# A change to a kernel

A Trainium2 kernel in raw Bass. Each change is traced through the code before it is run; then its result is given, and at the end why.

## The inputs

From the reference program:

~~~python
D_MODEL = 1024
BATCH = 1
SEQ = 256
DEPTH = 2
CHUNK = 64
MEM_LEN = 256
EPS = 1e-6
ROPE_THETA = 10000.0
MIX_WIDTH = D_MODEL // 2
A_HEAD_DIM = 64
A_HEADS = MIX_WIDTH // A_HEAD_DIM
A_KV_HEADS = A_HEADS // 4
A_WINDOW = 128
A_WIN_CHUNKS = A_WINDOW // CHUNK
B_BLOCK = 128
B_GROUPS = 4
B_GROUP_DIM = MIX_WIDTH // B_GROUPS
C_GROUPS = 8
C_CONV = 3
N_BRANCH = 3
X_HEADS = 4
X_HEAD_DIM = D_MODEL // X_HEADS
N_GROUPS = 4
EXPERTS_PER_GROUP = 8
N_EXPERTS = N_GROUPS * EXPERTS_PER_GROUP
TOP_K = 2
EXPERT_FF = D_MODEL // 2
MOE_BLOCK = 128
IN_WIDTHS = (A_HEADS * A_HEAD_DIM, A_KV_HEADS * A_HEAD_DIM, A_KV_HEADS * A_HEAD_DIM,
             MIX_WIDTH, MIX_WIDTH, MIX_WIDTH, MIX_WIDTH, MIX_WIDTH, N_BRANCH * D_MODEL)
IN_TOTAL = (A_HEADS + 2 * A_KV_HEADS) * A_HEAD_DIM + 5 * MIX_WIDTH + N_BRANCH * D_MODEL
kernel_name = 'hybrid_chunk_causal_swa_gmlp_shortconv_hmoe'
_drawn_inputs = setup_inputs
def setup_inputs(seed: int = 0) -> dict:
    key = jax.random.key(seed)
    ks = jax.random.split(key, 27)
    L, D = DEPTH, D_MODEL
    def nrm(k, shape, scale):
        return jax.random.normal(k, shape, jnp.float32) * scale
    return {
        'x': nrm(ks[0], (BATCH, SEQ, D), 1.0),
        'mem': nrm(ks[1], (BATCH, MEM_LEN, D), 1.0),
        'positions': jnp.broadcast_to(jnp.arange(SEQ, dtype=jnp.int32), (BATCH, SEQ)),
        'mix_norm': 1.0 + nrm(ks[2], (L, D), 0.05),
        'w_in': nrm(ks[3], (L, D, IN_TOTAL), D ** -0.5),
        'b_gate': nrm(ks[4], (L, N_BRANCH * D), 0.1),
        'attn_sinks': nrm(ks[5], (L, A_HEADS), 0.5),
        'gmlp_ln_g': 1.0 + nrm(ks[6], (L, MIX_WIDTH), 0.05),
        'gmlp_ln_b': nrm(ks[7], (L, MIX_WIDTH), 0.02),
        'gmlp_w_s': nrm(ks[8], (L, B_GROUPS, B_BLOCK, B_BLOCK), B_BLOCK ** -0.5),
        'gmlp_b_s': 1.0 + nrm(ks[9], (L, B_GROUPS, B_BLOCK), 0.1),
        'conv_w': nrm(ks[10], (L, C_CONV, MIX_WIDTH), C_CONV ** -0.5),
        'w_branch': nrm(ks[11], (L, N_BRANCH, MIX_WIDTH, D), MIX_WIDTH ** -0.5),
        'w_out': nrm(ks[12], (L, D, D), D ** -0.5),
        'xattn_norm': 1.0 + nrm(ks[13], (L, D), 0.05),
        'mem_norm': 1.0 + nrm(ks[14], (L, D), 0.05),
        'w_xq': nrm(ks[15], (L, D, D), D ** -0.5),
        'w_xkv': nrm(ks[16], (L, D, 2 * D), D ** -0.5),
        'w_xo': nrm(ks[17], (L, D, D), D ** -0.5),
        'ffn_norm': 1.0 + nrm(ks[18], (L, D), 0.05),
        'w_router_group': nrm(ks[19], (L, D, N_GROUPS), D ** -0.5),
        'b_router_group': nrm(ks[20], (L, N_GROUPS), 0.01),
        'w_router_expert': nrm(ks[21], (L, D, N_EXPERTS), D ** -0.5),
        'b_router_expert': nrm(ks[22], (L, N_EXPERTS), 0.01),
        'w_expert_in': nrm(ks[23], (L, N_EXPERTS, D, 2 * EXPERT_FF), D ** -0.5),
        'w_expert_out': nrm(ks[24], (L, N_EXPERTS, EXPERT_FF, D), EXPERT_FF ** -0.5),
        'final_norm': 1.0 + nrm(ks[25], (D,), 0.05),
    }
def setup_inputs(seed=0):
    import zlib
    import numpy as np
    out = dict(_drawn_inputs(seed))
    spreads = {}
    factors = {'attn_sinks': 8.0,
     'xattn_norm': 3.108,
     'mem_norm': 3.115,
     'b_router_expert': 2.929,
     'b_router_group': 3.493}
    for name, (base, spread) in spreads.items():
        noise = np.random.default_rng([zlib.crc32(name.encode()), seed]).standard_normal(out[name].shape)
        drawn = base * np.exp(spread * noise) if base else spread * noise
        out[name] = __import__('jax').numpy.asarray(drawn.astype(out[name].dtype))
    for name, factor in factors.items():
        out[name] = (out[name] * factor).astype(out[name].dtype)
    return out
~~~

## The kernel

This version passes the check below. Parts that the changes do not touch are left out, as marked.

~~~python
from contextlib import ExitStack
import numpy as np
import concourse.bass as bass
from concourse import mybir
F32 = mybir.dt.float32
F32R = mybir.dt.float32r
I32 = mybir.dt.int32
ALU = mybir.AluOpType
ACT = mybir.ActivationFunctionType
AX = mybir.AxisListType
P = 128
D = 1024
T = 256
L = 2
KC = D // P
TB = T // P
MW = 512
MC = MW // P
NE = 32
NG = 4
EPG = NE // NG
SL = 32
XB = (2 * T) // SL - 1
EPS = 1e-6
NEG = -1e30
R = 6
UNIT = 4096
SPARE = (3, 3)
EI = 8
# ... lines 30 to 36 stand in the diff
             + ["wo0", "wo1", "xq0", "xq1", "xo0", "xo1"])
def plan_units():
    number, first_expert, pieces, at = {}, [], [], 0
    for layer in range(L):
        names = [(layer, n) for n in (KV_UNITS if layer == 0 else []) + MIX_UNITS]
        for key in names:
            number[key] = at
# ... lines 44 to 52 left out
MIX_JOBS = ([("q", 2), ("k", 1), ("v", 1), ("u", 2), ("rot", 4), ("vg", 2), ("ws", 1), ("s", 4),
             ("cx", 2), ("cb", 2), ("pt", 4), ("cc", 2), ("pv", 2), ("mixed", 2)]
            + [(f"{n}{i}{h}", 2) for h in range(2) for i in range(3) for n in ("gate", "br")]
            + [("wo", 4), ("norm1", 1), ("xq", 2), ("xs", 2), ("xq", 2, 2), ("xpt", 2), ("xs", 2, 2), ("xpv", 2),
               ("xpt", 2, 2), ("xpv", 2, 2), ("xo", 3), ("htok", 2), ("xo", 1, 3), ("htok", 2, 2), ("router", 1)])
KV_JOBS = [("xk", 4), ("xv", 4)]
KV_LOAD_BEHIND = (15, 36, 54, 72)
KV_CAST_IN = (7, 13, 19, 25)
KV_PIECE_IN = (8, 9, 14, 15, 20, 21, 26, 27)
def plan_jobs():
    def jobs(layer, table):
        return [(layer, row[0], i + (row[2] if len(row) > 2 else 0)) for row in table for i in range(row[1])]
# ... lines 65 to 74 stand in the diff
        bank = 6 if early else bank_of.get(key[1], at % 8)
        if isinstance(bank, tuple):
            bank = bank[key[2]]
        if bank is None:
            bank, held = key[2], 4
        elif key[1] == "norm0":
            held = 0
        if key[1] not in bank_of and bank < held:
            bank = held
        plan[key] = [bank, 0, used[bank]]
        used[bank] += 1
        at = bank + 1
    ended = []
    for n, key in enumerate(order):
        if key[1] == "norm0" and key[0] > 0:
            ended += [(key[0] - 1, "moe", i) for i in range(4)]
        if key[1] != "moe":
# ... lines 92 to 95 left out
JOB = plan_jobs()
def jobs_before(layer, name, bank):
    keys = list(JOB)
    return sum(JOB[key][0] == bank for key in keys[:keys.index((layer, name, 0))])
def piece_job(layer, unit, half):
    if unit == "kv":
        return JOB[layer, "v", 0]
    if unit[:2] in ("xk", "xv", "wo", "xq", "xo"):
        return JOB[layer, unit[:2], 2 * int(unit[2]) + half]
    return JOB[layer, unit, half]
def trunk(nc, A, out):
    with ExitStack() as ctx:
        def sb(name, shape, dt=F32):
            return ctx.enter_context(nc.sbuf_tensor(name, shape, dt))
        def sem(name):
            return ctx.enter_context(nc.semaphore(name))
# ... lines 112 to 123 left out
        psum = ctx.enter_context(nc.psum_tensor("banks", [P, 8, 512], F32))
        cst = sb("cst", [P, C_END])
        ones = sb("ones", [P, P])
# ... lines 127 to 130 left out
        rbias = sb("rbias", [P, L, NG + NE])
# ... lines 132 to 139 left out
        wr = sb("wr", [P, KC, NG + NE])
# ... lines 141 to 143 left out
        tabi = sb("tabi", [1, 2 * 16 + 1], I32)
        zero = sb("zero", [P, P])
        mhat_dram = nc.dram_tensor("mhat", (P, KC * T), F32).ap()
        kv_dram = nc.dram_tensor("kv", (L, 2, P, KC * T), F32).ap()
        ident = cst[:, C_ID:C_ID + P]
        tri = cst[:, C_TRI:C_TRI + P]
        rotm = cst[:, C_ROT:C_ROT + P]
# ... lines 151 to 157 stand in the diff
            if len(shape) == 2:
                v = v.rearrange("p (a b) -> p a b", b=shape[1])
            if len(shape) == 3:
                v = v.rearrange("p (a b c) -> p a b c", b=shape[1], c=shape[2])
            return v
        def region(at, *shape):
            n = int(np.prod(shape))
            assert at + n <= AW, (at, n)
            return shaped(arena[:, at:at + n], shape)
        def over(name, base, at, *shape, dt=F32R):
            v = nc.alloc_sbuf_tensor_at(name, [P, int(np.prod(shape))], dt, offset=base + 4 * at)
# ... lines 169 to 171 left out
        htok_hi = over("htok_hi", hhi_at, 0, TB, D)
        htok_lo = over("htok_lo", arena_at, 0, TB, D)
# ... lines 174 to 181 left out
        v_made = region(0, TB, D)
        mem_raw = region(6528, TB, D)
        x_raw = region(8576, TB, D)
# ... lines 185 to 219 left out
        xTe = region(2048, KC, EI * SL)
# ... lines 221 to 223 left out
        rt = region(8660, 22, NE)
        place = region(9370, TB, NE)
        wtok = region(9434, TB, NE)
        mask = region(9498, TB, NE)
        tab = region(9562, 64)
# ... lines 229 to 243 left out
        bank_free = [sem(f"bank_free{i}") for i in range(8)]
        S = {n: sem(n) for n in (
            "acc_ready", "units_used", "act_step", "dve_step", "pool_step", "x_loaded", "mem_loaded", "cst_loaded", "small_loaded", "rows_loaded",
            "ws_loaded", "ln_loaded", "wr_loaded", "x_ready", "mem_ready", "sq_ready", "sum_ready", "std_ready", "h_full", "h_high", "h_ready",
            "vec_ready", "angles", "rope_ready", "qraw_ready", "qk_ready", "v_ready", "gelu_ready", "ln_std", "ln_var", "vn_ready",
            "ws_ready", "ws_masked", "s_shifted", "s_exped", "prob_ready", "probT_ready", "c_ready", "y_full", "y_high", "y_ready",
            "sig_ready", "sig_used", "merged_full", "merged_high", "merged_ready", "kv_made", "k_made", "k_stored", "v_stored", "kv_loaded",
# ... lines 251 to 254 left out
        def moe_sems(tag):
            return {n: sem(f"{n}_{tag}") for n in (
# ... lines 257 to 276 left out
        def job_begin(pe, layer, name, i=0):
            bank, _, before = JOB[layer, name, i]
            if before:
                pe.wait_ge(bank_free[bank], before)
            return psum[:, bank, :]
        def job_wait(eng, layer, name, i=0):
            bank, ready, _ = JOB[layer, name, i]
            eng.wait_ge(S["acc_ready"], ready)
            return psum[:, bank, :]
        def free(layer, name, i=0):
            return bank_free[JOB[layer, name, i][0]]
        block = ctx.enter_context(nc.Block())
        @block.sync
        def _(sp):
# ... lines 291 to 319 left out
            def load_dense(layer, name):
# ... lines 321 to 323 left out
                _, kc, n = src.shape
# ... lines 325 to 330 left out
            for layer in range(L):
# ... lines 332 to 341 left out
                def expert_unit(place, e, x, loaded):
                    src = w1[bass.ds(e, 1), x] if x < 2 else w2[bass.ds(e, 1)]
                    sp.dma_start(place, src.squeeze(0)).then_inc(loaded, 16)
# ... lines 345 to 374 left out
                else:
                    with sp.Fori(0, TURNS - 1) as turn:
                        for n in range(head + R, head + R + 3 * EI):
                            _, slot = expert_place(layer, n)
                            sp.wait_ge(S["units_used"], turn * (3 * EI) + (3 * NE * layer + n - R + 1))
# ... lines 380 to 386 left out
                sp.sem_inc(X["used"], 1)
                sp.wait_ge(S["table_ready"], layer + 1)
                count = sp.value_load(tabi[0:1, 32:33], min_val=0, max_val=XB)
# ... lines 390 to 397 left out
                sp.wait_ge(X["used"], count + 1)
                for x in range(3) if layer + 1 < L else []:
                    sp.sem_inc(slot_loaded[(u1 + x) % R], 16)
# ... lines 401 to 406 left out
        def _(pool):
            pool.memset(ones[:, :], 1.0).then_inc(S["pool_step"], 1)
        @block.scalar
        def _(act):
            steps = [0]
            def link(ins):
                steps[0] += 1
                ins.then_inc(S["act_step"], 1)
                act.wait_ge(S["act_step"], steps[0])
            def post(ins, stage):
                link(ins)
                act.sem_inc(S[stage], 1)
# ... lines 419 to 439 left out
            act.dma_start(cst[:, :], A["cst"]).then_inc(S["cst_loaded"], 16)
# ... lines 441 to 445 left out
            act.dma_start(posrow[:, :], A["positions"].broadcast_to([P, T])).then_inc(S["small_loaded"], 16)
            act.dma_start(sinks[:, :, :], A["attn_sinks"].unsqueeze(0).broadcast_to([P, L, 8])).then_inc(S["small_loaded"], 16)
            act.dma_start(rbias[:, :, 0:NG], A["b_router_group"].unsqueeze(0).broadcast_to([P, L, NG])).then_inc(S["small_loaded"], 16)
            act.dma_start(rbias[:, :, NG:], A["b_router_expert"].unsqueeze(0).broadcast_to([P, L, NE])).then_inc(S["small_loaded"], 16)
            two = lambda acc: acc.rearrange("p (c t) -> p c t", c=2)
            def evac(layer, name, i, dst, signal, func=None, view=two):
                src = view(job_wait(act, layer, name, i))
                post(act.copy(dst, src) if func is None else act.activation(dst, src, func), signal)
                act.sem_inc(free(layer, name, i), 1)
            def root(no, layer, name):
                acc = job_wait(act, layer, name)
                post(act.activation(std, acc[:, 0:T], ACT.Sqrt, bias=small[:, 95:96], scale=1.0 / D), "std_ready")
                act.sem_inc(free(layer, name), 1)
            n_norm, n_x = [0], [0]
            def token_roots(layer):
                for j in range(4):
                    acc = job_wait(act, layer, "htok", j)
# ... lines 463 to 489 left out
            def v_part(i):
                acc = two(job_wait(act, 0, "xv", i))
# ... lines 492 to 494 left out
                act.sem_inc(free(0, "xv", i), 1)
# ... lines 496 to 498 left out
            memory_high(0, lambda k: two(job_wait(act, 0, "mem", k // 2))[:, k % 2, :], m_hi)
# ... lines 500 to 509 left out
            acc = job_wait(act, 0, "memnorm")
            post(act.copy(mem_rstd, acc[:, 0:T]), "mem_rstd_ready")
            act.sem_inc(free(0, "memnorm"), 1)
# ... lines 513 to 537 left out
            for layer in range(L):
# ... lines 539 to 544 left out
                act.dma_start(lnt[:, 0, :], A["gmlp_ln_g"][layer:layer + 1].broadcast_to([P, MW])).then_inc(S["ln_loaded"], 16)
                act.dma_start(lnt[:, 1, :], A["gmlp_ln_b"][layer:layer + 1].broadcast_to([P, MW])).then_inc(S["ln_loaded"], 16)
                act.dma_start(bs[0:1, :], A["gmlp_b_s"][layer].rearrange("g i -> (g i)").unsqueeze(0)).then_inc(S["ln_loaded"], 16)
# ... lines 548 to 550 left out
                act.dma_start(wr[:, :, 0:NG], A["w_router_group"][layer].rearrange("(k p) n -> p k n", p=P)).then_inc(S["wr_loaded"], 16)
                act.dma_start(wr[:, :, NG:], A["w_router_expert"][layer].rearrange("(k p) n -> p k n", p=P)).then_inc(S["wr_loaded"], 16)
# ... lines 553 to 587 left out
                for i in range(2):
                    acc = job_wait(act, layer, "pv", i)
# ... lines 590 to 598 left out
                for h in range(2):
                    for i in range(3):
                        for j in range(2):
                            split_to(layer, f"gate{i}{h}", j)
                            acc = job_wait(act, layer, f"gate{i}{h}", j)
# ... lines 604 to 609 left out
                            act.sem_inc(free(layer, f"gate{i}{h}", j), 1)
                            act.sem_inc(S["sig_ready"], 1)
# ... lines 612 to 614 left out
                act.wait_ge(S["acc_ready"], JOB[layer, "gate21", 1][1])
# ... lines 616 to 621 left out
                act.wait_ge(S["acc_ready"], JOB[layer, "br21", 1][1])
# ... lines 623 to 634 left out
                def turned(i):
                    hp, tb = i // 2, i % 2
                    acc = job_wait(act, layer, "xpt", i)
# ... lines 638 to 640 left out
                    act.sem_inc(free(layer, "xpt", i), 1)
                    act.sem_inc(S["xprobT_ready"], 1)
# ... lines 643 to 655 left out
                for i in range(4):
# ... lines 657 to 659 left out
                    acc = job_wait(act, layer, "xpv", i)
# ... lines 661 to 666 left out
                for j in range(4):
                    half, tb = j // 2, j % 2
                    acc = job_wait(act, layer, "htok", j)
                    post(act.activation(htok_hi[:, tb, half * 512:half * 512 + 512].rearrange("t (k p) -> t k p", k=4),
                                        acc.rearrange("t (p k) -> t k p", k=4), ACT.Copy, scale=rstd_tok[:, tb:tb + 1]), "htok_high")
                def router_exps():
                    act.wait_ge(S["r_shift"], layer + 1)
                    link(act.activation(rt[:, 20, 0:8], rt[:, 20, 0:8], ACT.Exp))
                    post(act.activation(rt[:, 21, 0:2], rt[:, 21, 0:2], ACT.Exp), "r_exp")
                    link(act.activation(small[:, 58:59], small[:, 95:96], ACT.Silu))
                router_exps()
                def next_kv(n):
# ... lines 679 to 684 left out
                    if n in KV_PIECE_IN:
# ... lines 686 to 692 left out
                        if kind == 0:
                            act.dma_start(kv_dram[layer + 1, 0][:, i * 512:(i + 1) * 512], stage).then_inc(stored, 16)
                        else:
                            act.dma_start(kv_dram[layer + 1, 1].rearrange("p (t d) -> p t d", t=TB)[:, :, i * 256:(i + 1) * 256],
                                          two(stage)).then_inc(stored, 16)
                act.wait_ge(S["gff_loaded"], 32)
                def experts(Q, turn, ne, after=lambda e: None):
# ... lines 700 to 706 stand in the diff
                        act.activation(sg, psum[:, 4, (e % 2) * T:(e % 2) * T + P], ACT.Silu).then_inc(Q["silu_ready"], 1)
                        act.wait_ge(Q["swt_turned"], n0 + (e + 1))
                        act.copy(swt[:, e, :], psum[:, 7, 0:T]).then_inc(Q["swt_ready"], 1)
                        after(e)
                base = layer * TURNS
                if layer + 1 < L:
                    for turn in range(TURNS):
                        experts(main_sems, base + turn, EI, lambda e: next_kv(turn * EI + e))
                else:
                    experts(main_sems, base, EI)
                    with act.Fori(base + 1, base + TURNS) as turn:
                        experts(main_sems, turn, EI)
                act.wait_ge(S["table_ready"], layer + 1)
                count = act.value_load(tabi[0:1, 32:33], min_val=0, max_val=XB)
                with act.If(count > 0):
                    with act.Fori(0, count) as k:
# ... lines 723 to 727 left out
        def _(dve):
            steps = [0]
            def link(ins):
                steps[0] += 1
                ins.then_inc(S["dve_step"], 1)
                dve.wait_ge(S["dve_step"], steps[0])
            def post(ins, stage):
                link(ins)
                dve.sem_inc(S[stage], 1)
# ... lines 737 to 744 left out
            def bc(v, n):
                return v.unsqueeze(2).broadcast_to([P, v.shape[1], n])
# ... lines 747 to 756 left out
            def norm(col, layer, split_low):
# ... lines 758 to 760 left out
                for i in range(5):
# ... lines 762 to 766 left out
                    if split_low and i:
                        n_high[0] += 1
                        dve.wait_ge(S["h_high"], n_high[0])
                        part = slice(2 * i - 2, 2 * i)
# ... lines 771 to 776 left out
            for i in range(2):
                acc = job_wait(dve, 0, "vec", i)
                post(dve.tensor_copy(vec[:, i, :], acc[:, 0:ROWS]), "vec_ready")
                dve.sem_inc(free(0, "vec", i), 1)
            def k_part(i):
                acc = two(job_wait(dve, 0, "xk", i))
                post(dve.tensor_tensor(k_made[:, 2 * i:2 * i + 2, :], acc, mem_rstd.unsqueeze(1).broadcast_to([P, 2, T]),
                                       ALU.mult), "k_made")
                dve.sem_inc(free(0, "xk", i), 1)
            memory_low(0, lambda k: two(job_wait(dve, 0, "mem", k // 2))[:, k % 2, :], m_hi, m_lo)
# ... lines 787 to 799 left out
            for i in range(4):
                dve.wait_ge(S["mem_ready"], i + 1)
                part = mem_T[:, 2 * i:2 * i + 2, :]
# ... lines 803 to 827 left out
            def add_x(layer, name, i):
                acc = job_wait(dve, layer, name, i)
                dst = xT[:, 2 * i:2 * i + 2, :]
                post(dve.tensor_tensor(dst, dst, two(acc), ALU.add), "x_ready")
                dve.sem_inc(free(layer, name, i), 1)
            for layer in range(L):
# ... lines 834 to 850 left out
                for i in range(3):
                    acc = two(job_wait(dve, layer, "rot", i))
                    link(dve.tensor_tensor(tmp, acc, sin2, ALU.mult))
                    dve.sem_inc(free(layer, "rot", i), 1)
# ... lines 855 to 859 left out
                    else:
                        swapped = job_wait(dve, layer, "rot", 3)
                        link(dve.tensor_tensor(kraw[:, 0, :], kraw[:, 0, :], cosT[:, :], ALU.mult))
                        link(dve.tensor_tensor(kraw[:, 1, :], swapped[:, 0:T], cosT[:, :], ALU.mult))
                        dve.sem_inc(free(layer, "rot", 3), 1)
# ... lines 865 to 868 left out
                    dve.sem_inc(S["qk_ready"], 1)
# ... lines 870 to 873 left out
                for i in range(4):
                    g, p = i // 2, i % 2
                    acc = job_wait(dve, layer, "s", i).rearrange("p (h k) -> p h k", h=4)
# ... lines 877 to 883 left out
                    dve.sem_inc(free(layer, "s", i), 1)
                    dve.sem_inc(S["s_shifted"], 1)
# ... lines 886 to 909 left out
                job_wait(dve, layer, "pt", 3)
                link(dve.memset(z[:, :, 0:2], 0.0))
                for i in range(2):
                    split_to(layer, "cc", i)
                    dve.wait_ge(S["c_ready"], 4 * layer + 2)
                    acc = job_wait(dve, layer, "cc", i)
                    link(dve.tensor_tensor(z[:, 2 * i:2 * i + 2, 2:T + 2], cx[:, 2 * i:2 * i + 2, :], two(acc), ALU.mult))
                    dve.sem_inc(free(layer, "cc", i), 1)
                for i in range(2):
                    dve.wait_ge(S["y_high"], 4 * layer + i + 1)
                    acc = job_wait(dve, layer, "pv", i)
                    post(dve.tensor_tensor(ya_lo[:, 2 * i:2 * i + 2, :], two(acc), ya_hi[:, 2 * i:2 * i + 2, :].bitcast(F32),
                                           ALU.subtract), "y_ready")
                    dve.sem_inc(free(layer, "pv", i), 1)
# ... lines 924 to 930 left out
                for tb in range(TB):
                    acc = job_wait(dve, layer, "mixed", tb)
                    link(dve.tensor_tensor(uT[:, :, tb * P:(tb + 1) * P], uT[:, :, tb * P:(tb + 1) * P],
                                           acc.rearrange("p (g i) -> p g i", g=4), ALU.mult))
                    dve.sem_inc(free(layer, "mixed", tb), 1)
                dve.sem_inc(S["y_full"], 1)
# ... lines 937 to 944 left out
                def merged_part(i):
                    dve.wait_ge(S["merged_high"], 4 * layer + i + 1)
                    part = slice(2 * i, 2 * i + 2)
                    post(dve.tensor_tensor(merged_lo[:, part, :], merged[:, part, :], h_hi[:, part, :].bitcast(F32),
                                           ALU.subtract), "merged_ready")
                for h in range(2):
                    for i in range(3):
                        for j in range(2):
                            split_to(layer, f"gate{i}{h}", j)
                        for j in range(2):
# ... lines 955 to 961 left out
                            acc = job_wait(dve, layer, f"br{i}{h}", j)
# ... lines 963 to 970 left out
                            dve.sem_inc(free(layer, f"br{i}{h}", j), 1)
                            dve.sem_inc(S["sig_used"], 1)
                            if i == 2:
                                dve.sem_inc(S["merged_full"], 1)
# ... lines 975 to 985 left out
                def shift(i):
                    acc = job_wait(dve, layer, "xs", i).rearrange("p (h k) -> p h k", h=2)
# ... lines 988 to 992 left out
                    dve.sem_inc(free(layer, "xs", i), 1)
                    dve.sem_inc(S["xs_shifted"], 1)
# ... lines 995 to 1000 left out
                def o_part(i):
                    dve.wait_ge(S["o_high"], 4 * layer + i + 1)
                    acc = job_wait(dve, layer, "xpv", i)
                    part = slice(2 * i, 2 * i + 2)
                    post(dve.tensor_tensor(o_lo[:, part, :], two(acc), h_hi[:, part, :].bitcast(F32), ALU.subtract), "o_ready")
                    dve.sem_inc(free(layer, "xpv", i), 1)
# ... lines 1007 to 1028 left out
                acc = job_wait(dve, layer, "router")
                for tb in range(TB):
                    link(dve.scalar_tensor_tensor(logit[:, tb, :], acc[:, tb * (NG + NE):(tb + 1) * (NG + NE)], rstd_tok[:, tb:tb + 1],
                                                  rbias[:, layer, :], ALU.mult, ALU.add))
                dve.sem_inc(free(layer, "router"), 1)
                gm, ge, gi = rt[:, 0, 0:2], rt[:, 1, 0:8].rearrange("p (t n) -> p t n", t=2), rt[:, 2, 0:2]
                ex = rt[:, 20, 0:8].rearrange("p (t n) -> p t n", t=2)
                gl, el = logit[:, :, 0:NG], logit[:, :, NG:]
                def first_max(values, n, best, onehot, where):
                    io = iota[:, 0:n].unsqueeze(1).broadcast_to([P, TB, n])
                    link(dve.tensor_reduce(best, values, AX.X, ALU.max))
                    link(dve.tensor_tensor(onehot, values, bc(best, n), ALU.is_lt))
                    link(dve.scalar_tensor_tensor(onehot, onehot, 1000.0, io, ALU.mult, ALU.add))
                    link(dve.tensor_reduce(where, onehot, AX.X, ALU.min))
                    link(dve.tensor_tensor(onehot, io, bc(where, n), ALU.is_equal))
                first_max(gl, NG, gm, ge, gi)
                lem = rt[:, 4:6, :]
                oh1, oh2 = rt[:, 6:8, :], rt[:, 8:10, :]
                t1, t2, wi = rt[:, 10, 0:2], rt[:, 11, 0:2], rt[:, 12, 0:2]
                off = rt[:, 13, 0:8].rearrange("p (t n) -> p t n", t=2)
                link(dve.tensor_scalar(off, ge, -NEG, NEG, ALU.mult, ALU.add))
                link(dve.tensor_tensor(lem.rearrange("p t (g e) -> p t g e", g=NG), el.rearrange("p t (g e) -> p t g e", g=NG),
                                       off.unsqueeze(3).broadcast_to([P, TB, NG, EPG]), ALU.add))
                first_max(lem, NE, t1, oh1, wi)
                link(dve.scalar_tensor_tensor(lem, oh1, 2 * NEG, lem, ALU.mult, ALU.add))
                first_max(lem, NE, t2, oh2, wi)
                post(dve.tensor_tensor(mask[:, :, :], oh1, oh2, ALU.add), "mask_ready")
                def token_low(j):
                    half, tb = j // 2, j % 2
                    part = lambda v: v[:, tb, half * 512:half * 512 + 512].rearrange("t (k p) -> t k p", k=4)
                    dve.wait_ge(S["htok_high"], 4 * layer + j + 1)
                    acc = job_wait(dve, layer, "htok", j)
# ... lines 1061 to 1068 stand in the diff
                    if n in KV_CAST_IN:
                        split_to(layer + 1, KV_UNITS[KV_CAST_IN.index(n)], 1, ahead=0)
                acc = job_wait(dve, layer, "place")
# ... lines 1072 to 1079 stand in the diff
                    dve.wait_ge(Q["sel_used"], turn + 1)
                    build()
                    for e in range(ne):
                        dve.wait_ge(Q["silu_ready"], n0 + (e + 1))
                        dve.tensor_tensor(hh, sg, psum[:, 4, (e % 2) * T + P:(e % 2) * T + T], ALU.mult).then_inc(Q["hid_ready"], 1)
                        dve.wait_ge(Q["hid_ready"], n0 + (e + 1))
                        dve.transpose(hhT.rearrange("p (k s) -> p k s", k=4),
                                      hh.rearrange("p (r k) -> p k r", k=4)).then_inc(Q["hidT_ready"], 1)
                        dve.wait_ge(Q["y_done"], n0 + (e + 1))
                        dve.tensor_copy(ysb, psum[:, 5, 0:T]).then_inc(Q["y_copied"], 1)
# ... lines 1090 to 1099 stand in the diff
                    link(dve.tensor_scalar(w1, rt[:, 21, 0:2], 1.0, None, ALU.add))
                    link(dve.tensor_tensor(w1, w1, gs, ALU.mult))
                    link(dve.reciprocal(w1, w1))
                    link(dve.tensor_tensor(w2, w1, rt[:, 21, 0:2], ALU.mult))
                    link(dve.tensor_tensor(oh1, oh1, bc(w1, NE), ALU.mult))
                    link(dve.tensor_tensor(oh2, oh2, bc(w2, NE), ALU.mult))
                    link(dve.tensor_tensor(wtok[:, :, :], oh1, oh2, ALU.add))
# ... lines 1107 to 1113 stand in the diff
                                              ALU.is_equal).then_inc(Q["sel_ready"], 1)
                        before()
                        for tb in range(TB):
                            dve.wait_ge(Q["sel_ready"], turn * 4 + (tb * 2 + tb + 2 - tb * 2))
                            four = selw[:, tb].rearrange("p e (j s) -> p e j s", j=4)
                            w = wtok[:, tb, bass.ds(at, EI)].unsqueeze(2).unsqueeze(3).broadcast_to([P, EI, 4, SL])
                            dve.tensor_tensor(four, w, sel[:, tb].bitcast(F32).unsqueeze(2).broadcast_to([P, EI, 4, SL]),
                                              ALU.mult).then_inc(Q["sel_ready"], 1)
                        between()
                    experts(main_sems, turn, EI, build, after)
                def extra_blocks():
                    link(dve.tensor_reduce(tab[0:NE, 8:9], tab[0:NE, 0:7], AX.X, ALU.add))
                    dve.sem_inc(S["extra_ready"], 1)
                def spans():
                    acc = job_wait(dve, layer, "start")
                    link(dve.tensor_copy(tab[0:NE, 9:10], acc[0:NE, T:T + 1]))
                    dve.sem_inc(free(layer, "start"), 1)
                    link(dve.tensor_tensor(tab[0:NE, 10:11], tab[0:NE, 9:10], tab[0:NE, 8:9], ALU.add))
                    link(dve.tensor_scalar(tab[0:NE, 32:48], iota[0:NE, 0:16], tab[0:NE, 9:10], None, ALU.is_ge))
                    link(dve.tensor_scalar(tab[0:NE, 48:64], iota[0:NE, 0:16], tab[0:NE, 10:11], None, ALU.is_lt))
                    link(dve.tensor_tensor(tab[0:NE, 48:64], tab[0:NE, 48:64], tab[0:NE, 32:48], ALU.mult))
                    link(dve.tensor_scalar(tab[0:NE, 16:32], iota[0:NE, 0:16], tab[0:NE, 9:10], 1.0, ALU.subtract, ALU.add))
                    link(dve.tensor_tensor(tab[0:NE, 16:32], tab[0:NE, 16:32], tab[0:NE, 48:64], ALU.mult))
                    link(dve.tensor_scalar(tab[0:NE, 0:8], iota[0:NE, 0:8], 0.0, None, ALU.mult))
                    link(dve.tensor_scalar(tab[0:NE, 32:48], tab[0:NE, 48:64], idx[0:NE], None, ALU.mult))
                    dve.sem_inc(S["span_ready"], 1)
                def table():
                    acc = job_wait(dve, layer, "table")
                    link(dve.tensor_copy(tabi[0:1, 0:33], acc[0:1, T:T + 33]))
                    dve.sem_inc(free(layer, "table"), 1)
                    dve.sem_inc(S["table_ready"], 1)
                def first_turn_jobs(e):
                    if e < 2:
                        (spans, table)[e]()
# ... lines 1148 to 1150 left out
                if layer + 1 < L:
                    for turn in range(1, TURNS):
                        main_turn(base + turn, after=lambda e: next_kv(turn * EI + e))
                else:
                    with dve.Fori(base + 1, base + TURNS) as turn:
                        main_turn(turn)
                count = dve.value_load(tabi[0:1, 32:33], min_val=0, max_val=XB)
                with dve.If(count > 0):
                    with dve.Fori(0, count) as k:
                        e = dve.value_load(tabi[0:1, bass.ds(k, 1)], min_val=0, max_val=NE - 1)
                        b = dve.value_load(tabi[0:1, bass.ds(k + 16, 1)], min_val=0, max_val=7)
                        def build():
# ... lines 1163 to 1169 stand in the diff
                                w = wtok[:, tb, bass.ds(e, 1)].unsqueeze(2).broadcast_to([P, 4, SL])
                                dve.tensor_tensor(four, w, sel[:, tb, 0:1, :].bitcast(F32).broadcast_to([P, 4, SL]), ALU.mult).then_inc(Q["sel_ready"], 1)
                        experts(extra_sems[layer], k, 1, build)
                if layer + 1 < L:
                    split_to(layer + 1, "q", 0, ahead=0)
                for i in range(4):
                    add_x(layer, "moe", i)
# ... lines 1177 to 1183 left out
        def _(pe):
            def done(ins):
                ins.then_inc(S["acc_ready"], 1)
            def turn_in(name, src, loaded):
                pe.wait_ge(S[loaded], 16)
                for i in range(4):
                    acc = job_begin(pe, 0, name, i)
                    for c in range(2):
                        for tb in range(TB):
                            d = (2 * i + c) * P
                            ins = pe.transpose(acc[:, c * T + tb * P:c * T + (tb + 1) * P], src[:, tb, d:d + P], ident)
                    done(ins)
            n_norm = [0]
            def norm(layer, name):
                acc = job_begin(pe, layer, name)
                for i in range(4):
                    pe.wait_ge(S["sum_ready"], 4 * n_norm[0] + i + 1)
                    ins = pe.matmul(acc[:, 0:T], ones[:, :], hT[:, 2 * i, :], start=i == 0, stop=i == 3)
# ... lines 1202 to 1224 left out
            def dense_by_parts(layer, unit, job, x, waits, i0=0):
                w, acc = {}, {}
                for part, half in ((0, 0), (1, 0), (0, 1), (1, 1), (2, 0), (2, 1), (3, 0), (3, 1)):
                    if half == 0:
                        waits(part)
# ... lines 1230 to 1272 left out
            for layer in range(L):
# ... lines 1274 to 1396 left out
                dense_by_parts(layer, "xo0", "xo", o, lambda i: pe.wait_ge(S["o_ready"], 4 * layer + i + 1))
                def x_part(i):
                    pe.wait_ge(S["x_ready"], 4 + 12 * layer + 4 + i + 1)
                def turn_x(i):
                    for tb in range(TB):
                        acc = tok_acc[2 * (i // 2) + tb]
                        for k in (2 * i, 2 * i + 1):
                            ins = pe.transpose(acc[:, (k % 4) * P:(k % 4 + 1) * P], xT[:, k, tb * P:(tb + 1) * P], ident)
                        if i % 2:
                            done(ins)
                def route(i):
                    for k in (2 * i, 2 * i + 1):
                        for tb in range(TB):
                            ins = pe.matmul(router_acc[:, tb * (NG + NE):(tb + 1) * (NG + NE)], xT[:, k, tb * P:(tb + 1) * P], wr[:, k, :],
                                            start=k == 0 and tb == 0, stop=k == KC - 1, skip_group_check=True)
                    return ins
                dense(layer, "xo1", "xo", o, i0=2, halves=(0,))
                pe.wait_ge(S["wr_scaled"], layer + 1)
                tok_acc = [job_begin(pe, layer, "htok", j) for j in range(2)]
                router_acc = job_begin(pe, layer, "router")
# ... lines 1417 to 1421 left out
                dense(layer, "xo1", "xo", o, i0=2, halves=(1,))
                tok_acc += [job_begin(pe, layer, "htok", j) for j in range(2, 4)]
# ... lines 1424 to 1426 left out
                x_part(3)
                turn_x(3)
                done(route(3))
                def begin_sums():
                    pe.wait_ge(S["zero_ready"], 1)
                    for j in range(4):
                        acc = job_begin(pe, layer, "moe", j)
# ... lines 1434 to 1446 stand in the diff
                    done(pe.matmul(acc[0:NE, 0:1], tri[0:NE, 0:NE], tab[0:NE, 8:9], start=True, stop=True))
                def tables():
                    pe.wait_ge(S["span_ready"], layer + 1)
                    acc = job_begin(pe, layer, "table")[:, T:]
# ... lines 1451 to 1458 stand in the diff
                        pe.wait_ge(S["m_ready"], KC * (layer + 2))
                        if i < 4:
                            dense(layer + 1, f"xk{i // 2}", "xk", (next_hi, next_lo), i0=i - i % 2, halves=(i % 2,))
                        else:
                            dense_tokens(layer + 1, f"xv{i // 2 - 2}", "xv", (next_hi, next_lo), i0=i - i % 2 - 4, halves=(i % 2,))
                def experts(Q, turn, ne, slot_wait, slot_done, unit, small_jobs=(), between=lambda e: None):
                    n0 = turn * ne
                    pe.wait_ge(Q["sel_ready"], turn * 4 + 2)
                    def first_product(e, chunks):
                        G = psum[:, 4, (e % 2) * T:(e % 2) * T + T]
                        for k in chunks:
                            if k % 4 == 0:
                                slot_wait(e, k // 4)
                            w = unit(e, k // 4).rearrange("p (k a b) -> p k a b", k=4, a=2)
                            for j in range(4):
                                ins = pe.matmul(G[32 * j:32 * j + 32, :], xTe[:, k, e * SL:(e + 1) * SL],
                                                w[:, k % 4, :, j * P:(j + 1) * P], start=k == 0, stop=k == KC - 1,
                                                tile_position=(0, 32 * j))
                            if k == 3:
                                slot_done(ins)
# ... lines 1479 to 1491 stand in the diff
                        if r and small_jobs:
                            pe.wait_ge(Q["xe_ready"], turn * 8 + 2 * r)
                            first_product(0, (2 * r - 2, 2 * r - 1))
                    pe.wait_ge(Q["xe_ready"], turn * 8 + 8)
                    if small_jobs:
                        begin_sums()
                    for e in range(ne):
                        ins = first_product(e, (6, 7) if small_jobs and e == 0 else range(KC))
                        ins.then_inc(Q["gu_ready"], 1)
                        if e < len(small_jobs):
                            small_jobs[e]()
                        if e == 0:
                            pe.wait_ge(Q["sel_ready"], turn * 4 + 4)
                        if ne > 1 and e:
                            pe.wait_ge(Q["swt_ready"], n0 + e)
                        for tb in range(TB):
                            ins = pe.transpose(psum[:, 7, tb * P:(tb + 1) * P], selw[:, tb, e, :], ident)
                        ins.then_inc(Q["swt_turned"], 1)
                        between(e)
                        pe.wait_ge(Q["hidT_ready"], n0 + (e + 1))
                        slot_wait(e, 2)
                        w = unit(e, 2).rearrange("p (k n) -> p k n", k=4)
                        for k in range(4):
                            for j in range(4):
                                ins = pe.matmul(psum[32 * j:32 * j + 32, 5, 0:T], hhT[:, k * SL:(k + 1) * SL],
# ... lines 1517 to 1519 left out
                                if e == ne - 1 and k == 1 and j == 0:
                                    ins.then_inc(Q["sel_used"], 1)
                        ins.then_inc(Q["y_done"], 1)
                        pe.wait_ge(Q["y_copied"], n0 + (e + 1))
                        pe.wait_ge(Q["swt_ready"], n0 + (e + 1))
# ... lines 1525 to 1540 left out
                def main_turn(turn, small_jobs=(), between=lambda e: None):
# ... lines 1542 to 1551 left out
                    experts(main_sems, turn, EI, slot_wait, unit_done, lambda e, x: unit(e, x, first), small_jobs, between)
# ... lines 1553 to 1563 left out
                count = pe.value_load(tabi[0:1, 32:33], min_val=0, max_val=XB)
# ... lines 1565 to 1574 left out
                for j in range(4):
                    row = slice(32 * j, 32 * j + 1)
                    done(pe.matmul(psum[:, j, 0:2], zero[row, :], iota[row, 0:2], start=False, stop=True, skip_group_check=True,
                                   tile_position=(32 * j, 0)))
            norm(L, "norm0")
            for i in range(4):
                pe.wait_ge(S["h_full"], 4 * n_norm[0] - (2, 0)[i // 2])
                acc = job_begin(pe, L, "out", i)
                for c in range(4):
                    ins = pe.transpose(acc[:, c * P:(c + 1) * P], hT[:, 4 * (i // 2) + c, (i % 2) * P:(i % 2 + 1) * P], ident)
                done(ins)
# ... lines 1586 to 1589 left out
def constants():
    c = np.zeros((P, C_END), np.float32)
    p = np.arange(P)
    c[:, C_ID:C_ID + P] = np.eye(P)
    c[:, C_TRI:C_TRI + P] = p[:, None] < p[None, :]
    for m in range(P):
        source = m + 32 if m % 64 < 32 else m - 32
        c[source, C_ROT + m] = c[(source + 64) % P, C_RSW + m] = -1.0 if m % 64 < 32 else 1.0
        c[(m + 64) % P, C_SWAP + m] = 1.0
# ... lines 1599 to 1605 stand in the diff
def kernel(**inputs):
    import concourse.bacc as bacc
    from concourse.bass_utils import run_bass_kernel_spmd
    nc = bacc.Bacc("TRN2", target_bir_lowering=False, num_devices=1, dynamic_dma_scratch_size=1024)
    arrays, aps = {}, {}
    for name in _INS:
        a = np.ascontiguousarray(inputs[name])
        arrays[f"in_{name}"] = a
        aps[name] = nc.dram_tensor(f"in_{name}", a.shape, mybir.dt.from_np(a.dtype), kind="ExternalInput").ap()
    arrays["in_cst"] = constants()
    aps["cst"] = nc.dram_tensor("in_cst", (P, C_END), F32, kind="ExternalInput").ap()
# ... lines 1617 to 1620 left out
~~~

## The check

Each version is built for the chip and then run in the instruction-level simulator with its race detector on. The run must end, and the outputs must be finite and agree with the reference within bounds. A version can fail by a data race, a semaphore race, a deadlock, NaN or inf, wrong values, a read of memory that it has not written, or a refusal by the build. The simulator fills memory that was never written with NaN and refuses most reads of bytes that still belong to an earlier tile. The race detector takes semaphore waits and drains, with what follows from them, as order. Queue order serves between TensorE's matmuls and transposes, except in the row-tile case below; on another engine it does not order a compute instruction's write after an earlier compute instruction's read, whatever the distance. It also counts as data races, when nothing orders them, two engines on one PSUM bank and 32-partition quadrant, reads included; two matmuls from different row tiles of one tiling mode into one bank and quadrant; and two Pool instructions in which different Q7 cores both read or both write the same 16 partitions, the cores being counted from each operand's start partition. A wait on an engine's compute instruction covers its earlier compute instructions. Most reads of SBUF or PSUM bytes last written under another tensor's name are refused, padding included.

## Change 1, to the kernel above

~~~diff
--- before.py
+++ after.py
@@ -30,7 +30,7 @@
 TURNS = NE // EI
 ROW_MIX, ROW_GATE, ROW_CONV, ROW_XN, ROW_MN, ROW_FF, ROW_FIN = 0, 8, 32, 44, 52, 60, 68
 ROWS = 76
-C_ID, C_TRI, C_ROT, C_SWAP, C_RSW, C_INV, C_IOTA, C_IDX, C_THR, C_END = 0, 128, 256, 384, 512, 640, 641, 897, 898, 905
+C_ID, C_TRI, C_ROT, C_SWAP, C_RSW, C_INV, C_IOTA, C_IDX, C_THR, C_END = 0, 128, 256, 384, 512, 640, 641, 898, 899, 906
 KV_UNITS = ["xk0", "xk1", "xv0", "xv1"]
 MIX_UNITS = (["q", "kv", "u", "vg", "cx", "cb", "cc"]
              + [f"{n}{i}{h}" for h in range(2) for i in range(3) for n in ("gate", "br")]
@@ -65,10 +65,10 @@
     order = jobs(0, [("vec", 2), ("mem", 4), ("xk", 2), ("memnorm", 1), ("x", 4), ("xk", 2, 2), ("norm0", 1), ("xv", 4)])
     for layer in range(L):
         order += jobs(layer, ([("norm0", 1)] if layer else []) + MIX_JOBS)
-        order += jobs(layer, [("moe", 4), ("place", 1), ("start", 1), ("table", 1)])
+        order += jobs(layer, [("moe", 4), ("place", 1), ("count", 1), ("start", 1), ("table", 1)])
         order += jobs(layer + 1, KV_JOBS) if layer + 1 < L else []
     order += jobs(L, [("norm0", 1), ("out", 4)])
-    bank_of = {"xo": (0, 1, 4, 0), "htok": (5, 7, 2, 3), "router": 6, "moe": None, "place": 4, "start": 6, "table": 6}
+    bank_of = {"xo": (0, 1, 4, 0), "htok": (5, 7, 2, 3), "router": 6, "moe": None, "place": 4, "count": 6, "start": 6, "table": 6}
     plan, used, at, held = {}, [0] * 8, 0, 0
     for key in order:
         early = key[0] > 0 and key[1] in ("xk", "xv")
@@ -151,7 +151,7 @@
         swapm = cst[:, C_SWAP:C_SWAP + P]
         rotswap = cst[:, C_RSW:C_RSW + P]
         inv = cst[:, C_INV:C_INV + 1]
-        iota = cst[:, C_IOTA:C_IOTA + T]
+        iota = cst[:, C_IOTA:C_IOTA + T + 1]
         idx = cst[:, C_IDX:C_IDX + 1]
         thr = cst[:, C_THR:C_THR + 7]
         def shaped(v, shape):
@@ -700,7 +700,7 @@
                     n0 = turn * ne
                     for k in range(KC):
                         act.wait_ge(Q["gathered"], turn * 4 + (k // 2 + 1))
-                        act.activation(xTe[:, k, 0:ne * SL], psum[:, (7, 5)[k // 2 % 2], k % 2 * T:k % 2 * T + ne * SL], ACT.Copy,
+                        act.activation(xTe[:, k, 0:ne * SL], psum[:, (5, 7)[k // 2 % 2], k % 2 * T:k % 2 * T + ne * SL], ACT.Copy,
                                        scale=gff[:, layer, k:k + 1]).then_inc(Q["xe_ready"], 1)
                     for e in range(ne):
                         act.wait_ge(Q["gu_ready"], n0 + (e + 1))
@@ -1061,8 +1061,9 @@
                     post(dve.scalar_tensor_tensor(part(htok_lo), acc.rearrange("t (p k) -> t k p", k=4), rstd_tok[:, tb:tb + 1],
                                                   part(htok_hi).bitcast(F32), ALU.mult, ALU.subtract), "htok_ready")
                     dve.sem_inc(free(layer, "htok", j), 1)
+                link(dve.tensor_tensor(ex, gl, bc(gm, NG), ALU.subtract))
+                post(dve.tensor_tensor(rt[:, 21, 0:2], t2, t1, ALU.subtract), "r_shift")
                 token_low(0)
-                token_low(1)
                 def next_kv(n):
                     if n == KV_CAST_IN[0] - 1:
                         memory_low(layer + 1, lambda k: next_mhat[:, k, :], next_hi, next_lo)
@@ -1072,8 +1073,6 @@
                 pl = acc[:, 0:TB * NE].rearrange("p (t n) -> p t n", t=TB)
                 dve.wait_ge(S["mask_ready"], layer + 1)
                 link(dve.scalar_tensor_tensor(place[:, :, :], pl, 1.0, mask[:, :, :], ALU.add, ALU.mult))
-                link(dve.tensor_scalar(place[:, :, :], place[:, :, :], -1.0, None, ALU.add))
-                link(dve.tensor_scalar(tab[0:NE, 0:7], thr[0:NE], acc[0:NE, 64:65], None, ALU.is_lt))
                 dve.sem_inc(free(layer, "place"), 1)
                 def experts(Q, turn, ne, build, after=lambda e: None):
                     n0 = turn * ne
@@ -1090,10 +1089,12 @@
                         after(e)
                 base = layer * TURNS
                 def weights():
+                    token_low(1)
                     token_low(2)
                     token_low(3)
-                    link(dve.tensor_tensor(ex, gl, bc(gm, NG), ALU.subtract))
-                    post(dve.tensor_tensor(rt[:, 21, 0:2], t2, t1, ALU.subtract), "r_shift")
+                    counts = job_wait(dve, layer, "count")
+                    link(dve.tensor_scalar(tab[0:NE, 0:7], thr[0:NE], counts[0:NE, T + 64:T + 65], None, ALU.is_lt))
+                    dve.sem_inc(free(layer, "count"), 1)
                     dve.wait_ge(S["r_exp"], layer + 1)
                     gs, w1, w2 = rt[:, 14, 0:2], rt[:, 15, 0:2], rt[:, 16, 0:2]
                     link(dve.tensor_reduce(gs, ex, AX.X, ALU.add))
@@ -1107,7 +1108,7 @@
                 def main_turn(turn, before=lambda: None, between=lambda: None, after=lambda e: None):
                     def build():
                         Q = main_sems
-                        io = iota[:, 0:SL].unsqueeze(1).broadcast_to([P, EI, SL])
+                        io = iota[:, 1:SL + 1].unsqueeze(1).broadcast_to([P, EI, SL])
                         at = (turn - base) * EI
                         for tb in range(TB):
                             dve.tensor_tensor(sel[:, tb], bc(place[:, tb, bass.ds(at, EI)], SL), io,
@@ -1163,7 +1164,7 @@
                             Q = extra_sems[layer]
                             for tb in range(TB):
                                 dve.tensor_tensor(sel[:, tb, 0, :], place[:, tb, bass.ds(e, 1)].broadcast_to([P, SL]),
-                                                  iota[:, bass.ds(b * SL, SL)], ALU.is_equal).then_inc(Q["sel_ready"], 1)
+                                                  iota[:, bass.ds(b * SL + 1, SL)], ALU.is_equal).then_inc(Q["sel_ready"], 1)
                             for tb in range(TB):
                                 dve.wait_ge(Q["sel_ready"], k * 4 + (tb + 2))
                                 four = selw[:, tb, 0, :].rearrange("p (j s) -> p j s", j=4)
@@ -1434,13 +1435,20 @@
                         row = slice(32 * j, 32 * j + 1)
                         pe.matmul(acc[:, 0:2], zero[row, :], iota[row, 0:2], start=True, stop=False, skip_group_check=True,
                                   tile_position=(32 * j, 0))
+                def stay_warm(n):
+                    pe.wait_ge(bank_free[1], JOB[layer, "moe", 1][2])
+                    for _ in range(n):
+                        pe.matmul(psum[:, 1, 0:T], ident, iota[:, 0:T], start=True, stop=True)
+                stay_warm(11)
                 pe.wait_ge(S["mask_ready"], layer + 1)
                 acc = job_begin(pe, layer, "place")
                 pe.matmul(acc[:, 0:NE], tri, mask[:, 0, :], start=True, stop=True)
                 pe.matmul(acc[:, NE:2 * NE], tri, mask[:, 1, :], start=True, stop=False)
-                pe.matmul(acc[:, NE:2 * NE], ones[:, :], mask[:, 0, :], start=False, stop=True)
+                done(pe.matmul(acc[:, NE:2 * NE], ones[:, :], mask[:, 0, :], start=False, stop=True))
+                acc = job_begin(pe, layer, "count")[:, T:]
                 pe.matmul(acc[0:NE, 64:65], mask[:, 0, :], ones[:, 0:1], start=True, stop=False)
                 done(pe.matmul(acc[0:NE, 64:65], mask[:, 1, :], ones[:, 0:1], start=False, stop=True))
+                stay_warm(3)
                 def starts():
                     pe.wait_ge(S["extra_ready"], layer + 1)
                     acc = job_begin(pe, layer, "start")[:, T:]
@@ -1451,8 +1459,7 @@
                     pe.matmul(acc[0:1, 0:16], ones[0:NE, 0:1], tab[0:NE, 32:48], start=True, stop=True)
                     pe.matmul(acc[0:1, 16:32], ones[0:NE, 0:1], tab[0:NE, 16:32], start=True, stop=True)
                     done(pe.matmul(acc[0:1, 32:33], ones[0:NE, 0:1], tab[0:NE, 8:9], start=True, stop=True))
-                for bank in (5, 6, 7):
-                    pe.wait_ge(bank_free[bank], jobs_before(layer, "place", bank))
+                pe.wait_ge(bank_free[5], jobs_before(layer, "place", 5))
                 def next_kv(n):
                     if n in KV_PIECE_IN:
                         i = KV_PIECE_IN.index(n)
@@ -1479,13 +1486,17 @@
                         return ins
                     for r in range(4):
                         if small_jobs and r % 2 == 0:
-                            pe.wait_ge(S["htok_ready"], 4 * layer + r + 2)
+                            pe.wait_ge(S["htok_ready"], 4 * layer + r + 1)
+                        if small_jobs and r == 1:
+                            pe.wait_ge(bank_free[7], jobs_before(layer, "place", 7))
                         if r >= 2:
                             pe.wait_ge(Q["xe_ready"], turn * 8 + 2 * (r - 1))
                         for k in (2 * r, 2 * r + 1):
-                            acc = psum[:, (7, 5)[r % 2], k % 2 * T:k % 2 * T + ne * SL]
-                            for tb in range(TB):
-                                for part in (htok_hi, htok_lo):
+                            acc = psum[:, (5, 7)[r % 2], k % 2 * T:k % 2 * T + ne * SL]
+                            for part in (htok_hi, htok_lo):
+                                for tb in range(TB):
+                                    if small_jobs and k % 4 == 0 and part is htok_lo and tb == 1:
+                                        pe.wait_ge(S["htok_ready"], 4 * layer + r + 2)
                                     ins = pe.matmul(acc, part[:, tb, k * P:(k + 1) * P], sel[:, tb, 0:ne, :].rearrange("p e s -> p (e s)"),
                                                     start=tb == 0 and part is htok_hi, stop=tb == 1 and part is htok_lo)
                         ins.then_inc(Q["gathered"], 1)
@@ -1599,7 +1610,7 @@
     half = 32
     inv = np.power(np.float32(10000.0), -np.arange(half, dtype=np.float32) / np.float32(half)).astype(np.float32)
     c[:, C_INV] = inv[p % half]
-    c[:, C_IOTA:C_IOTA + T] = np.arange(T)
+    c[:, C_IOTA:C_IOTA + T + 1] = np.arange(T + 1)
     c[:, C_IDX] = p
     c[:, C_THR:C_THR + 7] = SL * np.arange(1, 8)
     return c
~~~

### Trace

1. Hunks in order.
 - Constants: `C_IOTA` grows from 256 to 257 columns, and `C_IDX`, `C_THR`, `C_END` move by one.
 - Plan: a job `count` between `place` and `start`, bank 6.
 - `iota` view: T+1 columns.
 - ACT: gather banks become `(5, 7)`.
 - DVE: `r_shift` moves ahead of `token_low(0)`; `token_low(1)` moves into `weights`.
 - DVE: the subtraction of 1 from `place` goes, and the `tab` comparison moves into `weights`, read from `count`.
 - DVE: `sel` compares with `iota` offset by 1, in main and extra turns.
 - PE: `stay_warm` writes bank 1; `place` and `count` each get a `done`; the bank 5, 6, 7 waits become bank 5 only.
 - PE gathers: banks swapped, `htok_ready` thresholds split, bank 7 wait at r=1, loops reordered to part outside, tb inside.
 - `constants()`: the fill is widened.

2. Do the constants still line up? 641+257=898 for `C_IDX`, 899 for `C_THR`, plus 7 gives 906. `c[:, C_IOTA:C_IOTA + T + 1] = np.arange(T + 1)` fills exactly 257 columns. `cst` grows by 4 bytes per partition.

3. One-based places. `place` is now (rank+1)*mask, so a chosen token has 1 or more and an unchosen one 0. The main compare uses iota columns 1..32. The extra compare uses `bass.ds(b * SL + 1, SL)`; b=7 gives 225..256, the last filled column. Zero never matches, and the highest rank 255 becomes 256. Selections are the same as before.

4. Does the added job keep `acc_ready` in step? `order` now has place, count, start, table; PE issues `done` on the third place matmul, on the second count matmul, then in `starts` and `tables`. The counts agree. `count` begins after bank 6's earlier frees, the router's among them, which DVE gives before the mask. `starts` needs count's free, which `weights` gives before `r_exp` is awaited.

5. Column and value of `count`. PE writes `job_begin(...)[:, T:]` at 64:65, absolute column 320. DVE reads `counts[0:NE, T + 64:T + 65]`, also 320, after `job_wait`. The first matmul has start=True and clears bank 6, quadrant 0, where no group is open. `extra_blocks` reads `tab[0:NE, 0:7]`; the call that passes `weights` and `extra_blocks` is left out (lines 1148 to 1150), but `before()` precedes `between()` in `build`.

6. Can `stay_warm` disturb bank 1? It waits `bank_free[1]` for `JOB[layer, "moe", 1][2]`, all earlier jobs of the bank, xo 1 included, which `add_x` frees ahead of the router. It does not wait on anything that needs the place job. The operands `ident` and `iota` are both loaded fp32. It leaves data and has_written bits in columns 0:256.
 `begin_sums` later issues `pe.matmul(acc[:, 0:2], zero[row, :], ..., start=True)` with 128 output partitions. The Trainium skill (PSUM page) says such a first matmul clears the bits of the whole bank in the quadrants written, so the following sums overwrite the leftovers. As to row tiles, `begin_sums` stands behind `xe_ready` 8, which ACT gives after gathers issued later than `stay_warm`; that is ordered.

7. Gather banks by hand. r=0 goes to bank 5, r=1 to 7, r=2 to 5, r=3 to 7; ACT reads `(5, 7)[k // 2 % 2]`, the same sequence. r=2 waits xe_ready 8·turn+2, so k=0,1 have left bank 5. r=3 waits +4, so k=2,3 have left bank 7. In a middle turn, say 2, the previous turn ended with PE waiting `y_copied` (bank 5) and `swt_ready` (bank 7). Turn 0: bank 5 is awaited before, bank 7 at r=1, whose free comes from `token_low(1)`.

8. Does the wait split deadlock? DVE gives sel_ready 1 and 2, then runs `weights`: token_low(1), (2), (3), each needing only ACT's `htok_high`; then count, already issued; then r_exp, which needs r_shift, now posted earlier. PE at k=0 waits htok_ready 4·layer+2, which token_low(1) gives. No circle on the printed lines.

9. Which data do the gathers of r=0 read? For k=0 the order is now htok_hi tb=0, htok_hi tb=1, htok_lo tb=0, then the wait for 4·layer+2, then htok_lo tb=1. Writers: ACT writes `htok_hi[:, tb, half * 512:...]` with j=half*2+tb, so `htok_hi[:, 1, 0:512]` is j=1. DVE's `token_low(j)` waits `htok_high` 4·layer+j+1 and then writes htok_lo.
 Before the second hi matmul PE has waited htok_ready 4·layer+1, which is token_low(0), which waited htok_high 4·layer+1, which is ACT's j=0 only. Is j=1's ACT write ordered before PE's read?

10. Other paths from ACT's j=1 to that read.
 - `sel_ready` 2: DVE builds sel before `before()`, so before token_low(1); its chain holds mask, place and token_low(0), none waiting on htok_high 2.
 - `r_shift`: goes from DVE to ACT. The return, `r_exp`, is awaited inside `weights`, after sel_ready 2.
 - `bank_free[5]`: given by token_low(0). `bank_free[7]`: given by token_low(1), but awaited only at r=1.
 - `xe_ready`: first awaited at r=2.
 - Router free and `rstd_tok`: they rest on the token roots, which precede the normalised writes.
 - Bank 4 and 6 begins and `stay_warm`'s bank 1: earlier xo and router frees by DVE.
 In the old code `4 * layer + r + 2` covered token_low(1), hence ACT's j=1, before any gather. That order is gone for the first hi tb=1 matmul. The left-out PE lines 1417 to 1421, 1424 to 1426 and 1542 to 1551 might hold a wait; nothing printed does.

11. The same question at r=2: k=4 reads htok_hi tb=1 of half 1, ACT's j=3, after htok_ready 4·layer+3. There PE has also waited xe_ready 2, an ACT instruction issued after all four htok activations, and each of these was linked. So r=2 is ordered, and only r=0 stands open. At k=0 the open write and read are `htok_hi[:, 1, 0:512]` and its columns 0:128, by ACT and PE.

12. In time ACT most likely finishes j=1 long before DVE has ranked the experts, so values would come out right; but elapsed time is no order for the detector. Weighing: constants, one-based places, count, bank swap and warm-up matmuls close. The open access is PE's read of `htok_hi` for tb=1 at k=0 against ACT's write for j=1, unordered on every schedule in layer 0 already. The forecast is a data race; the residual doubt is an unseen wait, or a detector that credits later increments of `htok_high` to the satisfied wait.

Verdict before the run: it fails with a data race (chance of passing: 27 in 100).

### Result

The version failed with a data race.

~~~text
RaceCondition: Single-core race (core 0)
READ(htok_hi_51) without proper synchronization with prior op WRITE(htok_hi_51) which is Activation instruction #220, but this READ is only synchronized with Activation instructions through #219.
Prior Instruction I-1692 : ACT Activation wait:S[acc_ready]>=101 out=[dt.float32r@htok_hi_51_set+1024:[[2048, 128], [1, 512]]] in=[dt.float32@banks_set+3584:[[4096, 128], [1, 4], [4, 128]], 0, dt.float32@small_set+57:[[96, 128], [1, 1]], 0] func=ActivationFunctionType.Copy  update:S[act_step]++1
Current Instruction I-8665 :  PE Matmult out=[dt.float32@banks_set+2560:[[4096, 128], [1, 256]]] in=[dt.float32r@sel_69_set+256:[[512, 128], [1, 256]], dt.float32r@htok_hi_51_set+1024:[[2048, 128], [1, 128]]] start_tensor_calc=False stop_tensor_calc=False tile_size=(128, 128) tile_position=(0, 0) 
~~~

## Trying a fix

Steps 9 and 10 found this fault: the message's PE matmul reads htok_hi_51 from +1024 (tb=1, k=0), which ACT's j=1 writes, PE being ordered only through Activation #219. PE must await `htok_high` for that block; this keeps the htok_lo wait late.

~~~diff
--- before.py
+++ after.py
@@ -1496,4 +1496,6 @@
                             for part in (htok_hi, htok_lo):
                                 for tb in range(TB):
+                                    if small_jobs and k % 4 == 0 and part is htok_hi and tb == 1:
+                                        pe.wait_ge(S["htok_high"], 4 * layer + r + 2)
                                     if small_jobs and k % 4 == 0 and part is htok_lo and tb == 1:
                                         pe.wait_ge(S["htok_ready"], 4 * layer + r + 2)
~~~

At k=0 the wait counts 4 * layer + 2, which ACT gives only after its linked j=1 write, so that read is ordered. At k=4 it counts 4 * layer + 4, already given. ACT's htok writes need no gather, so no circle arises, and increments beyond the count follow the counted ones on ACT. The bank swap, the later token_low(1) or the warm-up matmuls could still hide a second fault. Chance of passing: 85 in 100.

The patched version passed the check.

The pass confirms that the wait for ACT's j=1 orders the read; the patched version was not run on a chip. It cures the fault and keeps `token_low(1)` in `weights`. Given up is only the overlap of the second high product at k=0 with ACT's j=1 write. At k=4 the count was already covered by `xe_ready`, as the forecast says, so no run shows that it is needed there.

## Why change 1 failed

A matmul that reads a slice another engine wrote needs a wait that covers that write, directly or through the waits behind it. The rule is the check's own, and the Trainium skill's overview calls unsynced concurrent access a real hazard.

Before the change, `4 * layer + r + 2` on `htok_ready` stood at r=0 ahead of every gather and covered ACT's j=1 write through `token_low(1)`. The change leaves only `4 * layer + 1` ahead of the second high product.

The order is missing on a chip too. Whether PE would ever overtake ACT, with DVE's expert ranking between, is not run.

The trace in hindsight. The forecast was right, by the true cause. Steps 9 and 10 decided it. Step 9 holds, and so does step 10's finding, but its line on `xe_ready` is false: with `small_jobs`, PE first awaits it at r=1, behind that round's gathers (`if r and small_jobs:`). That is still after the read at k=0, so the finding does not change.

Recounted: `T + 64` = 320; the last iota column is 7·32+32 = 256; `C_END` is 906.

The result settles step 10's doubt: the left-out PE lines hold no saving wait. It also settles step 12's about detector credit, since PE was synchronized only through #219. Step 5 rested on a left-out call. The patched version's pass supports the closings of steps 3 to 8. It does not test step 11's, because its added wait stands at r=2 as well.

To carry over. When a wait is split and the loops under it are reordered, list for each operand of each matmul which engine wrote that slice and which count covers it. A wait on the low parts' semaphore may have been covering the high parts as well.
